# A change to a kernel

A Trainium2 kernel in raw Bass. Each change is traced through the code before it is run; then its result is given, and at the end why.

## The inputs

From the reference program:

~~~python
D_MODEL = 2048
BATCH = 1
SEQ = 256
DEPTH = 1
POOL_WIDTH = D_MODEL // 2
POOL_WINDOWS = (2, 4, 8, 16)
N_POOL_GROUPS = len(POOL_WINDOWS)
POOL_GROUP = POOL_WIDTH // N_POOL_GROUPS
N_Q_HEADS = 16
N_KV_HEADS = 4
GROUP = N_Q_HEADS // N_KV_HEADS
HEAD_DIM = D_MODEL // N_Q_HEADS
NSA_WIDTH = N_Q_HEADS * HEAD_DIM
KV_WIDTH = N_KV_HEADS * HEAD_DIM
CMP_BLOCK = 32
CMP_STRIDE = 16
CMP_HIDDEN = 2 * HEAD_DIM
SEL_BLOCK = 64
N_SEL = 16
WINDOW = 512
Q_BLOCK = 128
ROPE_THETA = 10000.0
EPS = 1e-6
NEG = -1e30
FORCE = 1e6
N_BRANCHES = 2
IN_SPLITS = (POOL_WIDTH, POOL_WIDTH, NSA_WIDTH, KV_WIDTH, KV_WIDTH, KV_WIDTH, KV_WIDTH,
             KV_WIDTH, KV_WIDTH, NSA_WIDTH, 3 * N_Q_HEADS)
D_IN = sum(IN_SPLITS)
CHUNK = 64
N_MEM = 256
N_BRANCH = 3
D_CONV = D_MODEL // 2
CONV_WIDTH = 31
ATTN_HEAD_DIM = 64
D_ATTN = D_MODEL // 2
N_ATTN_HEADS = D_ATTN // ATTN_HEAD_DIM
LEFT_CHUNKS = 8
BAND = LEFT_CHUNKS + 1
MAX_REL = 256
N_MEM_HEADS = 4
D_MEM = D_MODEL // 2
def setup_inputs(seed=0):
    out = dict(first_inputs(seed))
    for name, value in second_inputs(seed + 1).items():
        if name != "x":
            out[name + "_2"] = value
    return out
def setup_inputs(seed=0):
    import zlib
    import numpy as np
    out = dict(_drawn_inputs(seed))
    spreads = {}
    factors = {'cmp_pe_k': 8.0,
     'cmp_w1_k': 2.922,
     'cmp_w2_k': 2.794,
     'cmp_pe_v': 6.514,
     'b_merge': 8.0,
     'mem_norm_g_2': 8.0,
     'gate_b_2': 4.125,
     'conv_b_2': 14.578,
     'conv_ln_b_2': 29.385,
     'rel_bias_2': 25.253,
     'ffn_conv_b_2': 11.954,
     'conv_ln_g_2': 8.0,
     'ffn_norm_g_2': 4.615}
    for name, (base, spread) in spreads.items():
        noise = np.random.default_rng([zlib.crc32(name.encode()), seed]).standard_normal(out[name].shape)
        drawn = base * np.exp(spread * noise) if base else spread * noise
        out[name] = __import__('jax').numpy.asarray(drawn.astype(out[name].dtype))
    for name, factor in factors.items():
        out[name] = (out[name] * factor).astype(out[name].dtype)
    return out
~~~

## The kernel

This version passes the check below. Parts that the changes do not touch are left out, as marked.

~~~python
from contextlib import ExitStack
import numpy as np
import concourse.bass as bass
from concourse import mybir
F32 = mybir.dt.float32
F32R = mybir.dt.float32r
ALU = mybir.AluOpType
ACT = mybir.ActivationFunctionType
AX = mybir.AxisListType
P = 128
T = 256
D = 2048
KD = D // P
POOL_WIDTH = 1024
HEADS, KV_HEADS, HEAD_DIM = 16, 4, 128
KV_WIDTH = KV_HEADS * HEAD_DIM
CMP_BLOCK, CMP_STRIDE = 32, 16
N_CMP = (T - CMP_BLOCK) // CMP_STRIDE + 1
N_BLOCKS = KV_HEADS * N_CMP
N_GATES = 3 * HEADS
EPS = 1e-6
NEG = -1e30
D_CONV, CONV_WIDTH = 1024, 31
D_ATTN, A_HEADS, A_DIM, CHUNK, MAX_REL = 1024, 16, 64, 64, 256
N_MEM, M_HEADS, M_DIM = 256, 4, 256
D_FF = 5632
FFN_TAPS = 3
UNIT = 256
TILE_K = 8
WIDE, WIDE_K = 512, 4
C_UPOOL = 0
C_GPOOL = C_UPOOL + POOL_WIDTH
C_Q = C_GPOOL + POOL_WIDTH
C_KC = C_Q + D
C_VC = C_KC + KV_WIDTH
C_KS = C_VC + KV_WIDTH
C_VS = C_KS + KV_WIDTH
C_KW = C_VS + KV_WIDTH
C_VW = C_KW + KV_WIDTH
C_GNSA = C_VW + KV_WIDTH
# ... lines 41 to 46 left out
C2_QM = C2_V + D_ATTN
# ... lines 48 to 68 left out
        at, n = CONST_AT[name]
# ... lines 70 to 101 left out
SIGNALS = """
    w_hi w_lo w_lo_first tile
    h_sq h_ms norm_col h_apply h_hi h_lo
# ... lines 105 to 117 stand in the diff
    d_const0 d_const d_vec d_xin0 d_xin1 d_xin2 d_xin3 d_raw0 d_raw1 d_raw2 d_w2k d_w2v
# ... lines 119 to 121 left out
SLOTS = 3
# ... lines 123 to 127 left out
def two_blocks(nc, A, out):
    with ExitStack() as ctx:
        S = {name: ctx.enter_context(nc.semaphore(name)) for name in SIGNALS.split()}
        KB = 1024
# ... lines 132 to 135 left out
        def at(name, kb, shape, dt=F32):
            names[0] += 1
            size = 4 * int(np.prod(shape[1:]))
            assert kb * KB + size <= ARENA, (name, kb, size)
            return nc.alloc_sbuf_tensor_at(f"{name}_{names[0]}", shape, dt, offset=base + int(kb * KB)).ap()
# ... lines 141 to 146 stand in the diff
        stats = at("stats", 206.25, [P, 128])
# ... lines 148 to 157 left out
        def halves(bank):
            return bank[:, :].rearrange("p (c t) -> p c t", c=2)
        def pair(x, j):
            return x[:, 2 * j:2 * j + 2, :]
        class Split:
            def __init__(self, name, kb_hi, kb_lo, nk, made, n=T, pad=0):
# ... lines 164 to 179 stand in the diff
        x_rows, out_rows = by_rows(A["x_rows"]), by_rows(out)
        x2_dram = nc.dram_tensor("x2_scratch", (P, 2 * D), F32).ap().rearrange("p (o n) -> p o n", o=2)
        wide_cols = lambda c: slice(c * WIDE, (c + 1) * WIDE)
        x_sb = at("x", RC, [P, KD, T])
        x_squares = at("x_squares", RA, [P, KD, T])
        sq = [at("sq", 184 + 2 * i, [P, 2, T]) for i in range(2)]
        sumsq, rstd = at("sumsq", 188, [P, T]), at("rstd", 189, [P, T])
        h = Split("h", RA, RA + 16, KD, lambda k: ("h_lo", k // 2 + 1))
        q1 = at("q", RB, [P, HEADS, T])
        k_sel, k_win = at("k_sel", RB + 16, [P, KV_HEADS, T]), at("k_win", RB + 20, [P, KV_HEADS, T])
        v_sel, v_win = at("v_sel", RB + 24, [P, 2, KV_WIDTH]), at("v_win", RB + 28, [P, 2, KV_WIDTH])
        raw_c = [at("kc_raw", RC, [P, KV_HEADS, T]), at("vc_raw", RC + 4, [P, KV_HEADS, T])]
        kb = at("kb", RC + 8, [P, CMP_BLOCK, N_BLOCKS])
        kbs = [Split("kb", RD, RD + 8, CMP_BLOCK, lambda k: ("kb_lo", min(k + 2, CMP_BLOCK - 1) // 8 + 1), N_BLOCKS, P - N_BLOCKS)]
        kbs.append(kbs[0].counted(lambda k: ("kb_lo", 5 + min(k + 2, CMP_BLOCK - 1) // 8)))
        evac_tmp = [at("evac_tmp", 168 + 2 * i, [P, 2, T]) for i in range(2)]
        s_buf = [at("scores", 172 + 3.125 * i, [P, 800]) for i in range(2)]
        pt_buf = at("pT", 178.25, [P, 1024])
        kc_t = at("kc", 182.25, [P, KV_HEADS, 16])
# ... lines 199 to 201 left out
        w2_sb = [at("w2k", 190, [P, 2, HEAD_DIM]), at("w2v", 191, [P, 2, HEAD_DIM])]
# ... lines 203 to 209 stand in the diff
        pooled = [Split("pooled", 191.375, 193.375, 2, lambda k: ("pooled_lo", 1))]
# ... lines 211 to 219 left out
        x2_scaled = [at("x2_scaled", (168, 180)[i], [P, 2, WIDE]) for i in range(2)]
        mtmp = [at("merge_tmp", 172 + 4 * i, [P, 2, WIDE]) for i in range(2)]
        msq = [*sq, at("mem_normed", 192, [P, 2, T]), at("mem_normed", 199.5 + 264 * 4 / KB, [P, 2, T])]
        mem_sb = at("mem", RC, [P, KD, T])
        mn = Split("mn", RA, RA + 16, KD, lambda k: ("mn_lo", k // 2 + 1))
        x1 = at("x1", RD, [P, 2, D])
        xn = Split("xn", RB, RB + 16, KD, lambda k: ("turned_lo", KD + k + 1))
        k_mem, v_mem = at("k_mem", RC, [P, 8, T]), at("v_mem", RC + 8, [P, 2, D_ATTN])
        glu = at("glu", RD, [P, 8, PAD + T])
        cy = at("conv_y", RA + 24, [P, 8, T])
        yc = Split("yc", RX, RX + 8, 8, lambda k: ("yc_lo", k // 2 + 1))
# ... lines 231 to 241 left out
        qm = at("q_mem", RA + 8, [P, 8, T])
# ... lines 243 to 257 left out
        units, tiles, FIRST, LAST = [], [], {}, {}
        uses = []
        def unit(name, i, w, rows, col, moving, form="channel", n=UNIT):
            nk = (rows[1] - rows[0]) // P
            view = (w.rearrange("p (k n) -> p k n", n=n) if form == "narrow"
                    else w[rows[0]:rows[1], col:col + n].rearrange("(k p) n -> p k n", p=P))
            step = {UNIT: TILE_K, WIDE: WIDE_K}.get(n, nk)
            FIRST[name, i] = len(tiles)
            for a in range(0, nk, step):
                tiles.append((view[:, a:min(a + step, nk), :], len(units), a))
            LAST[name, i] = len(tiles) - 1
            units.append((name, i, moving, form, n, len(uses)))
            uses.extend((len(units) - 1, o) for o in range(2 if n == WIDE or form == "joint" else 1))
        w_in, w_in2, rows = A["w_in"], A["w_in_2"], (0, D)
        w1 = [A["cmp_w1_" + s].rearrange("l d f -> (l d) f") for s in "kv"]
        for s, col in enumerate((C_KC, C_VC)):
# ... lines 274 to 280 stand in the diff
        unit("gates", 0, A["w_gates"], rows, 0, h, "narrow", N_GATES)
# ... lines 282 to 293 stand in the diff
                unit("mix", 3, A["pool_mix"][3], (0, UNIT), 0, pooled[3])
            unit("ya", c, A["w_pool_out"], (0, POOL_WIDTH), c * WIDE, ypool, "token", WIDE)
# ... lines 296 to 308 stand in the diff
            unit("glu_a", j, w_in2, rows, C2_A + j * UNIT, xn)
# ... lines 310 to 314 left out
        for u in range(2):
            unit("v2", u, w_in2, rows, C2_V + u * WIDE, xn, "token", WIDE)
# ... lines 317 to 323 stand in the diff
        for c in range(4):
# ... lines 325 to 332 left out
        before = [("h_ms", 0), ("h_std", 0), ("split", 0), ("h_apply", 0), ("split", 1), ("h_apply", 1), ("split", 2),
                  ("h_apply", 2), ("h_apply", 3)]
        beside = [[] for _ in range(N_TILES)]
        def place(tile, name, i):
            beside[tile].append((name, i))
        for s, t in enumerate((LAST["raw", 1], LAST["cmp", 0])):
# ... lines 339 to 341 left out
            c = LAST["cmp", s]
# ... lines 343 to 348 stand in the diff
            t = LAST["rope", 11] + 4 * hd
# ... lines 350 to 391 left out
        steps = []
# ... lines 393 to 430 left out
        def lo_ready(t):
# ... lines 432 to 437 stand in the diff
            return 2 * n + o + 1 if n < 4 else 8 + 2 * (2 * (n - 4) + o + 1)
        def released(u, o):
            name, i = units[u][:2]
# ... lines 441 to 464 stand in the diff
# ... lines 465 to 469 left out
        def wide_bank(name, i, o):
            u = units[[u[:2] for u in units].index((name, i))]
            return main[(u[5] + o) % 3], ("tile", tile_done(name, i)) if o else ("half", wide.index((name, i)) + 1)
        block = ctx.enter_context(nc.Block())
        def parts_of(t):
            src = tiles[t][0]
            nk, n = src.shape[1], src.shape[2]
            return [buf[t % SLOTS][:, 0:nk * n].rearrange("p (k n) -> p k n", n=n) for buf in (raw, w_hi, w_lo)]
        @block.sync
        def _(e):
            for j in range(4):
                e.dma_start(x_sb[:, 4 * j:4 * j + 4, :], xT[:, 4 * j:4 * j + 4, :]).then_inc(S[f"d_xin{j}"], 16)
            e.dma_start(vecs, A["vecs"]).then_inc(S["d_vec"], 16)
# ... lines 483 to 495 left out
        def _(e):
            held = {}
            def chunk_there(moving, k):
                name, v = moving.made(k)
                if held.get(name, 0) < v:
                    e.wait_ge(S[name], v)
                    held[name] = v
            def three(dst, first, a, b, c, d):
                e.matmul(dst, a, b, start=first, stop=True, skip_group_check=True)
                e.matmul(dst, a, d, start=False, stop=True, skip_group_check=True)
                return e.matmul(dst, c, b, start=False, stop=True, skip_group_check=True)
            def work(t):
                _, u, a = tiles[t]
                name, i, mv, form, n, use = units[u]
                bank = main[use % 3]
                src, hi, lo = parts_of(t)
                nk = src.shape[1]
# ... lines 513 to 521 left out
# ... lines 522 to 544 stand in the diff
                    bank, tok = main[(use + o) % 3], slice(o * P, (o + 1) * P)
# ... lines 546 to 555 left out
            def joint_work(t, name, i, mv, use, hi, lo, nk, a):
                for o in range(2):
                    bank, cols = main[(use + o) % 3], slice(o * P, (o + 1) * P)
                    if o and a == 0:
                        for sig, v in released(*uses[use - 2]):
# ... lines 561 to 567 stand in the diff
                    elif t == LAST[name, i]:
                        m.then_inc(S["half"], 1)
            def h_ms(_):
# ... lines 571 to 719 left out
            def h2_val(hd):
# ... lines 721 to 726 left out
                else:
                    e.wait_ge(S["turned_lo"], 2 * KD)
# ... lines 729 to 739 stand in the diff
# ... lines 740 to 752 left out
            def hm_val(m):
                e.wait_ge(S["hm_pt"], m + 1)
# ... lines 755 to 761 stand in the diff
# ... lines 762 to 764 left out
            steps = {"h_ms": h_ms, "hid": hid_turn, "kc_mm": kc_mm, "vc_mm": vc_mm, "gate_turn": gate_turn, "h1_score": h1_score,
# ... lines 766 to 776 left out
            for o in range(2):
                for t in range(N_TILES - SLOTS, N_TILES):
                    _, u, a = tiles[t]
                    name, i, mv, form, n, use = units[u]
                    src, hi, lo = parts_of(t)
# ... lines 782 to 784 left out
        def _(e):
            def split(t):
                src, hi, _ = parts_of(t)
                e.wait_ge(S[f"d_raw{t % SLOTS}"], 16 * (t // SLOTS + 1))
                if t >= SLOTS:
                    e.wait_ge(S["tile"], t - SLOTS + 1)
                e.activation(hi, src, ACT.Copy).then_inc(S["w_hi"], 1)
            def preload_sqrt(_):
# ... lines 793 to 804 stand in the diff
                    e.wait_ge(S[full], count)
                    e.activation(dst[:, o, :], bank[:, :], ACT.Copy).then_inc(S[sig], 1)
            def v_out(i):
                wide_out("v_tok", i, (v_sel, v_win)[i], "v_tok")
# ... lines 809 to 827 stand in the diff
                e.activation(pooled[g].hi, pu, ACT.Copy).then_inc(S["pooled_hi"], 1)
# ... lines 829 to 833 left out
            def gate0_out(c):
                for o in range(2):
                    e.wait_ge(S["g0_add"], 2 * c + o + 1)
                    e.activation(th1[:, o, :], th1[:, o, :], ACT.Tanh, scale=0.5).then_inc(S["g0_tanh"], 1)
            def gate1_out(c):
                for o in range(2):
# ... lines 840 to 851 stand in the diff
                    e.activation(pair(of.hi, 2 * c + b), turned_bank(c, b), ACT.Copy).then_inc(S["turned_hi"], 2)
# ... lines 853 to 857 left out
            def m2_hi(c):
                if c == 0:
# ... lines 860 to 868 stand in the diff
                    e.wait_ge(S["glu_done"], j)
                e.activation(a_buf, z, ACT.Copy, scale=0.5).then_inc(S["a_copy"], 1)
            def g_out(j, z):
# ... lines 872 to 882 left out
            def gt_out(n):
# ... lines 884 to 893 stand in the diff
                    e.wait_ge(S[full], count)
# ... lines 895 to 897 left out
            def ff_taps(n):
                j, which = n // 2, n % 2
                dst = (fv, fg)[which][j % 2]
# ... lines 901 to 1200 left out
        def _(e):
            def split(t):
                src, hi, lo = parts_of(t)
                if t < SLOTS:
                    return
                e.wait_ge(S["w_hi"], t + 1)
                e.tensor_tensor(lo, src, hi.bitcast(F32), ALU.subtract).then_inc(S["w_lo"], 1)
# ... lines 1208 to 1214 stand in the diff
                sin = const("sin").unsqueeze(1).broadcast_to([P, 2, T])
# ... lines 1216 to 1242 stand in the diff
                        e.wait_ge(S["up_dve"], n)
                    e.tensor_tensor(dst[:, :, d:], src[:, :, d:], src[:, :, :T - d], ALU.add).then_inc(S["up_dve"], 1)
                    e.tensor_copy(dst[:, :, 0:d], src[:, :, 0:d]).then_inc(S["up_dve"], 1)
                    n += 2
                    src = dst
                rc = const("rcnt")[:, 16 * g:16 * g + 16].unsqueeze(1).broadcast_to([P, 2, 16])
                e.wait_ge(S["up_dve"], n)
                e.tensor_tensor(src[:, :, 0:16], src[:, :, 0:16], rc, ALU.mult).then_inc(S["up_dve"], 1)
                e.scalar_tensor_tensor(pu[:, :, 16:], src[:, :, 16:], 1.0 / w, pu[:, :, 16:], ALU.mult, ALU.subtract).then_inc(S["up_dve"], 1)
                e.wait_ge(S["up_dve"], n + 1)
                e.tensor_tensor(pu[:, :, 0:16], src[:, :, 0:16], pu[:, :, 0:16], ALU.subtract).then_inc(S["up_dve"], 1)
# ... lines 1254 to 1259 stand in the diff
                    k = 2 * g + c
# ... lines 1261 to 1272 left out
            def gate1_out(c):
                e.wait_ge(S["d_gate"], 32 * 5)
# ... lines 1275 to 1282 stand in the diff
                e.wait_ge(S["h1_out"], 2 * c + 2)
                e.tensor_tensor(o, o, th, ALU.mult).then_inc(S["gn_dve"], 1)
# ... lines 1285 to 1299 left out
                    e.tensor_tensor(pair(of.lo, 2 * c + b), turned_bank(c, b), v, ALU.subtract).then_inc(S["turned_lo"], 2)
# ... lines 1301 to 1322 left out
                    e.tensor_tensor(th2[:, o, :], wide_full("gt", n, o), th2[:, o, :], ALU.add).then_inc(S["gt_add"], 1)
# ... lines 1324 to 1330 left out
                        e.scalar_tensor_tensor(m, th, 1.0, z, ALU.add, ALU.mult).then_inc(S["y_dve"], 1)
                    else:
                        e.scalar_tensor_tensor(th, th, 1.0, z, ALU.add, ALU.mult).then_inc(S["y_dve"], 1)
                        e.wait_ge(S["y_dve"], y_count(n, o) - 1)
                        e.scalar_tensor_tensor(m, m, 0.5 if br == 1 else 1.0, th, ALU.mult, ALU.add).then_inc(S["y_dve"], 1)
# ... lines 1336 to 1338 left out
                    e.scalar_tensor_tensor(hres[:, o, wide_cols(c)], wide_full("wo", c, o), 0.5, x2r[c % 2][:, o, :], ALU.mult,
                                           ALU.add).then_inc(S["h_done"], 1)
# ... lines 1341 to 1347 left out
                    e.tensor_tensor(fz[n % 2][:, o, :], wide_bank("ff", n, o)[0][:, 0:T], fr[n % 2][:, o, :],
                                    ALU.add).then_inc(S["ff_add"], 1)
# ... lines 1350 to 1373 left out
            def row_rstd_of(n, rows_, squares, before_):
                e.wait_ge(S["row_sq"], squares)
                e.tensor_reduce(row_sum[n][:, rows_], row_sums[n][:, rows_, :], AX.X, ALU.add).then_inc(S["tn_sum"], 1)
                e.wait_ge(S["tn_std"], before_ + 1)
# ... lines 1378 to 1384 stand in the diff
                for j in range(8):
# ... lines 1386 to 1390 left out
                        e.tensor_tensor(pair(x_squares, j), pair(x_sb, j), pair(x_sb, j), ALU.mult).then_inc(S["h_ms"], 1)
                        n += 1
                        e.wait_ge(S["h_ms"], n)
                    e.tensor_tensor(a, a, b, ALU.add).then_inc(S["h_ms"], 1)
                    n += 1
            def h_std(_):
# ... lines 1397 to 1535 left out
                e.tensor_reduce(sumsq, cy.rearrange("p k t -> p t k"), AX.X, ALU.add).then_inc(S["cv_sum"], 1)
# ... lines 1537 to 1541 left out
                    e.scalar_tensor_tensor(v, mean, -1.0 / D_CONV, v, ALU.mult, ALU.add).then_inc(S["cv_center"], 1)
            def cv_sum2(_):
                e.wait_ge(S["cv_sq"], 1)
                e.tensor_reduce(sumsq, glu[:, :, 0:T].rearrange("p k t -> p t k"), AX.X, ALU.add).then_inc(S["cv_sum"], 1)
# ... lines 1546 to 1551 left out
                    e.tensor_tensor(v, v, rstd.unsqueeze(1).broadcast_to([P, 4, T]), ALU.mult).then_inc(S["cv_scale"], 1)
# ... lines 1553 to 1555 left out
                e.scalar_tensor_tensor(v, ln_tmp[j % 2], 1.0, v, ALU.add, ALU.mult).then_inc(S["cv_silu"], 1)
# ... lines 1557 to 1623 left out
            def fn_gain(c):
                if c == 0:
                    e.wait_ge(S["d_gain"], 16 * 5)
                for o in range(2):
# ... lines 1628 to 1634 stand in the diff
# ... lines 1635 to 1654 left out
        def _(e):
# ... lines 1656 to 1676 left out
                    e.tensor_tensor(pair(mn.lo, j), msq[j % 4], pair(mn.hi, j).bitcast(F32), ALU.subtract).then_inc(S["mn_lo"], 1)
# ... lines 1678 to 1688 left out
            def ff_out(n):
# ... lines 1690 to 1693 left out
                e.tensor_tensor(z, z, rstd.unsqueeze(1).broadcast_to([P, 2, T]), ALU.mult).then_inc(S["ff_z"], 1)
            steps = {"split": split, "kb_add": kb_add, "h1_coef": h1_coef, "mn_split": nm_apply, "glu_pad": glu_pad,
                     "h2_bias": h2_bias}
            pad_from = CMP_BLOCK * N_BLOCKS
            e.memset(kbs[0].flat_hi[:, pad_from:].bitcast(F32), 0.0).then_inc(S["kb_pad"], 1)
            e.memset(kbs[0].flat_lo[:, pad_from:].bitcast(F32), 0.0).then_inc(S["kb_pad"], 1)
            for name, i in before:
                if name in steps:
                    steps[name](i)
# ... lines 1703 to 1718 left out
    parts = {
        "norm_w": chunks(layer("norm_w")), "pool_scale": chunks(layer("pool_scale")),
        "pe_k": layer("cmp_pe_k").T, "pe_v": layer("cmp_pe_v").T,
        "mix_norm": chunks(layer("mix_norm_g_2")), "mem_norm": chunks(layer("mem_norm_g_2")),
        "conv_w": taps(layer("conv_w_2")), "conv_b": chunks(layer("conv_b_2")),
        "ln_g": chunks(layer("conv_ln_g_2")), "ln_b": chunks(layer("conv_ln_b_2")),
# ... lines 1725 to 1748 left out
    got = run(nc, [arrays], core_ids=[0]).results[0]["out"]
    return np.ascontiguousarray(got)[None]
~~~

## The check

Each version is built for the chip and then run in the instruction-level simulator with its race detector on. The run must end, and the outputs must be finite and agree with the reference within bounds. A version can fail by a data race, a semaphore race, a deadlock, NaN or inf, wrong values, a read of memory that it has not written, or a refusal by the build. The simulator fills memory that was never written with NaN and refuses most reads of bytes that still belong to an earlier tile.

## Change 1, to the kernel above

~~~diff
--- before.py
+++ after.py
@@ -105,13 +105,13 @@
     raw rope_swap rope_dve v_tok half kb_add kb_pad kb_hi kb_lo cmp_tanh cmp_rows cmp_turn hid w2_mm kc_sw kc_dve vc
     gate_tanh gate_rows gate_turn gate6
     h1_score h1_mask h1_exp h1_coef h1_p h1_flip h1_pt_act h1_pt_dve h1_val h1_out
-    gp_tanh gp_done up_copy up_dve pooled_hi pooled_lo mix_dve ypool_hi ypool_lo
+    gp_tanh gp_done up_dve pooled_hi pooled_lo mix_dve ypool_hi ypool_lo
     g0_add g0_tanh ya_done g1_add g1_tanh gn_tanh gn_dve o_hi o_lo yb_dve x1_done
     std rstd nm_sq nm_add nm_apply mn_hi mn_lo turn row_sq tn_sum tn_std tn_rstd x2_done x2_scaled turned_hi turned_lo
     mkv a_copy gl_tanh glu_done glu_pad qkv2
-    cv_first cv_tap cv_sum cv_center cv_sq cv_scale cv_gain cv_tanh cv_silu yc_hi yc_lo
+    right joined cv_first cv_tap cv_sum cv_center cv_sq cv_scale cv_gain cv_tanh cv_silu yc_hi yc_lo
     h2_bias h2_score h2_mask h2_exp h2_prob h2_flip h2_pt h2_val h2_out
-    gt_add gt_tanh y_dve qm ao_hi ao_lo
+    gt_add gt_tanh y_dve ao_hi ao_lo
     hm_score hm_max hm_exp hm_prob hm_flip hm_pt hm_val hm_out mo_hi mo_lo
     h_done ff_right ff_add ff_z ff_id ff_tap ff_tanh ff_gate gated_hi gated_lo down
     fn_gain fn_out_dve fn_out_act
@@ -141,6 +141,7 @@
         raw = [at("w_raw", 8 * i, [P, TILE_K * UNIT]) for i in range(SLOTS)]
         w_hi = [at("w_hi", 24 + 8 * i, [P, TILE_K * UNIT], F32R) for i in range(SLOTS)]
         w_lo = [at("w_lo", 48 + 8 * i, [P, TILE_K * UNIT], F32R) for i in range(SLOTS)]
+        w_parts = at("w_parts", 24, [P, 2, SLOTS, TILE_K * UNIT], F32R)
         RB, RA, RC, RD, RX = 72, 104, 136, 152, 168
         vecs = at("vecs", 195.5, [P, NVEC])
         consts = at("consts", 199.5, [P, NCONST])
@@ -164,16 +165,22 @@
                 self.flat_hi = at(name + "_hi", kb_hi, [P, nk * n + pad], F32R)
                 self.flat_lo = at(name + "_lo", kb_lo, [P, nk * n + pad], F32R)
                 self.hi, self.lo = (f[:, 0:nk * n].rearrange("p (k n) -> p k n", n=n) for f in (self.flat_hi, self.flat_lo))
-                self.made = made
+                self.whole = at(name + "_parts", kb_hi, [P, 2, int(kb_lo - kb_hi) * KB // 4], F32R) if kb_lo - kb_hi < 32 else None
+                self.made, self.n = made, n
+            def parts(self, k):
+                return self.whole[:, :, k * self.n:(k + 1) * self.n]
             def counted(self, made):
                 again = Split.__new__(Split)
                 again.flat_hi, again.flat_lo, again.hi, again.lo, again.made = self.flat_hi, self.flat_lo, self.hi, self.lo, made
+                again.whole, again.n = self.whole, self.n
                 return again
         class Joint:
             def __init__(self, name, kb, nk, made):
                 self.both = at(name, kb, [P, nk, 2 * T], F32R)
                 self.hi, self.lo = self.both[:, :, 0:T], self.both[:, :, T:]
                 self.made = made
+            def parts(self, k):
+                return halves(self.both[:, k, :])
         chunked = lambda ap: ap.rearrange("(k p) t -> p k t", p=P)
         xT, memT = chunked(A["x"]), chunked(A["mem"])
         by_rows = lambda ap: ap.rearrange("(o p) n -> p o n", p=P)
@@ -203,7 +210,12 @@
         kc_raw2, kc_sw = at("kc2", 192, [P, KV_HEADS, N_CMP]), at("kcsw", 192.25, [P, KV_HEADS, N_CMP])
         hid_rows = at("hid_rows", 192.5, [N_BLOCKS, T])
         gate_rows = at("gate_rows", 193.5, [N_GATES, T])
+        gate_part = at("gate_part", 172, [N_GATES, T])
         cmp_th = at("cmp_tanh", 194.5, [N_BLOCKS, T])
+        rights = {"rope": at("right", 186, [P, 2, T]), "gpool": at("right", RC + 8, [P, 2, T]), "mk": at("right", RC + 14, [P, 2, T]),
+                  "qm": at("right", RA + 24, [P, 2, T])}
+        rights["upool"], rights["gnsa"] = rights["gpool"], rights["rope"]
+        gn_z = [at("gate_nsa", 190 + 2 * i, [P, 2, T]) for i in range(2)]
         pgate = at("pool_gate", RC, [P, 8, T])
         pu = at("pool_u", 185.375, [P, 2, T])
         pp = [at("pool_sum", 187.375 + 2 * i, [P, 2, T]) for i in range(2)]
@@ -274,7 +286,7 @@
             for u in range(2):
                 unit("raw", 2 * s + u, w_in, rows, col + u * UNIT, h)
         for i in range(4):
-            unit("rope", i, w_in, rows, (C_KS, C_KW)[i // 2] + i % 2 * UNIT, h)
+            unit("rope", i, w_in, rows, (C_KS, C_KW)[i // 2] + i % 2 * UNIT, h, "joint")
         unit("cmp", 0, w1[0], (0, CMP_BLOCK * HEAD_DIM), 0, kbs[0], "blocks")
         for i in range(2):
             unit("v_tok", i, w_in, rows, (C_VS, C_VW)[i], h, "token", WIDE)
@@ -282,12 +294,12 @@
         for u in range(8):
             if u == 1:
                 unit("cmp", 1, w1[1], (0, CMP_BLOCK * HEAD_DIM), 0, kbs[1], "blocks")
-            unit("rope", 4 + u, w_in, rows, C_Q + u * UNIT, h)
+            unit("rope", 4 + u, w_in, rows, C_Q + u * UNIT, h, "joint")
         for j in range(4):
-            unit("gpool", j, w_in, rows, C_GPOOL + j * UNIT, h)
+            unit("gpool", j, w_in, rows, C_GPOOL + j * UNIT, h, "joint")
             if j >= 1:
                 unit("mix", j - 1, A["pool_mix"][j - 1], (0, UNIT), 0, pooled[j - 1])
-            unit("upool", j, w_in, rows, C_UPOOL + j * UNIT, h)
+            unit("upool", j, w_in, rows, C_UPOOL + j * UNIT, h, "joint")
         for c in range(4):
             unit("gate0", c, A["w_merge"], rows, c * WIDE, h, "token", WIDE)
             if c == 0:
@@ -296,13 +308,13 @@
         for c in range(4):
             unit("gate1", c, A["w_merge"], rows, D + c * WIDE, h, "token", WIDE)
         for c in range(8):
-            unit("gnsa", c, w_in, rows, C_GNSA + c * UNIT, h)
+            unit("gnsa", c, w_in, rows, C_GNSA + c * UNIT, h, "joint")
         for c in range(4):
             unit("yb", c, A["w_nsa_out"], rows, c * WIDE, o_split, "token", WIDE)
         for c in range(4):
             unit("wout", c, A["w_out"], rows, c * WIDE, merged, "token", WIDE)
         for u in range(4):
-            unit("mk", u, A["w_mem_kv"], rows, u * UNIT, mn)
+            unit("mk", u, A["w_mem_kv"], rows, u * UNIT, mn, "joint")
         for u in range(2):
             unit("mv", u, A["w_mem_kv"], rows, D_ATTN + u * WIDE, mn, "token", WIDE)
         for j in range(4):
@@ -317,7 +329,7 @@
         for br, (w, moving) in enumerate(((A["w_conv_out"], yc), (A["w_attn_out"], ao), (A["w_mem_out"], mo))):
             if br == 1:
                 for u in range(4):
-                    unit("qm", u, w_in2, rows, C2_QM + u * UNIT, xn)
+                    unit("qm", u, w_in2, rows, C2_QM + u * UNIT, xn, "joint")
             for c in range(4):
                 unit("gt", 4 * br + c, w_in2, rows, C2_GATES + br * D + c * WIDE, xn, "token", WIDE)
                 unit("y", 4 * br + c, w, (0, 1024), c * WIDE, moving, "token", WIDE)
@@ -343,6 +355,8 @@
             place(c + 1, "hid", s)
             place(c + 2, "kc_mm" if s == 0 else "vc_mm", 0)
             place(c + 3, "kc" if s == 0 else "vc", 0)
+        for i in range(12):
+            place(LAST["rope", i] + 1, "rope_turn", i)
         place(LAST["gates", 0] + 1, "gate_turn", 0)
         place(LAST["gates", 0] + 2, "gate_place", 0)
         for hd in range(HEADS):
@@ -432,6 +446,9 @@
             return ("w_lo_first", t + 1) if t < SLOTS else ("w_lo", t - SLOTS + 1)
         def tile_done(name, i):
             return LAST[name, i] + 1
+        SUMS = [u[:2] for u in units if u[3] in ("joint", "blocks", "narrow") and u[0] != "ff"]
+        def joined(name, i):
+            return 2 * SUMS.index((name, i)) + 2
         def up_base(g):
             return sum(2 * (f + 1) + 3 for f in range(g))
         def y_count(n, o=1):
@@ -441,24 +458,21 @@
             if name == "v_tok":
                 return [("v_tok", 2 * i + o + 1)]
             if name == "mv":
-                return [("mkv", 2 * i + o + 5)]
+                return [("mkv", 2 * i + o + 1)]
             if name == "v2":
                 return [("qkv2", 2 * i + o + 9)]
             if name in ("ff", "wout", "wo", "down", "gate0", "ya", "gate1", "gt"):
                 return [({"ff": "ff_add", "wout": "x1_done", "wo": "h_done", "down": "down", "gate0": "g0_add", "ya": "ya_done",
                           "gate1": "g1_add", "gt": "gt_add"}[name], 2 * i + o + 1)]
-            if name == "rope":
-                return [("rope_swap", i + 1), ("rope_dve", 3 * i + 1)]
+            if (name, i) in SUMS:
+                return [("joined", joined(name, i) - (2 if name in ("cmp", "gates") else 1) + o)]
             if name == "y":
                 return [("y_dve", y_count(i, o) - (1 if i >= 4 else 0))]
             if name == "yb":
                 return [("yb_dve", 4 * i + 2 * o + 1)]
             return [{
-                "raw": ("raw", i + 1), "cmp": ("cmp_rows", i + 1), "gates": ("gate_tanh", 1),
-                "gpool": ("gp_done", i + 1), "upool": ("up_copy", i + 1), "mix": ("mix_dve", 2 * i + 2),
-                "gnsa": ("gn_dve", 2 * i + 1), "mk": ("mkv", i + 1),
+                "raw": ("raw", i + 1), "mix": ("mix_dve", 2 * i + 2),
                 "glu_a": ("a_copy", i + 1), "glu_g": ("gl_tanh", i + 1), "q2": ("qkv2", i + 1), "k2": ("qkv2", i + 5),
-                "qm": ("qm", i + 1),
             }[name]]
         def bank_of(name, i):
             return main[units[[u[:2] for u in units].index((name, i))][5] % 3], tile_done(name, i)
@@ -522,23 +536,24 @@
                 if form == "joint":
                     joint_work(t, name, i, mv, use, hi, lo, nk, a)
                     return
-                for o in range(1 if form in ("blocks", "narrow") else 2):
+                if form in ("blocks", "narrow"):
+                    for kk in range(nk):
+                        k = a + kk
+                        chunk_there(mv, k)
+                        if form == "blocks":
+                            rows_, cols_ = mv.whole[:, :, k * N_BLOCKS:k * N_BLOCKS + 64], w_parts[:, :, t % SLOTS, kk * n:(kk + 1) * n]
+                        else:
+                            rows_, cols_ = w_parts[:, :, t % SLOTS, kk * n:kk * n + 64], mv.parts(k)
+                        m = e.matmul(halves(bank), rows_, cols_, start=k == 0, stop=True, skip_group_check=True)
+                    m.then_inc(S["tile"], 1)
+                    return
+                for o in range(2):
                     for kk in range(nk):
                         k = a + kk
                         first = a == 0 and o == 0 and kk == 0
                         chunk_there(mv, k)
-                        if form == "channel":
-                            cols = slice(o * P, (o + 1) * P)
-                            m = three(bank[:, o * T:(o + 1) * T], first, hi[:, kk, cols], mv.hi[:, k, :], lo[:, kk, cols], mv.lo[:, k, :])
-                        elif form == "token":
-                            tok = slice(o * P, (o + 1) * P)
-                            m = three(bank[:, o * T:o * T + n], first, mv.hi[:, k, tok], hi[:, kk, 0:n], mv.lo[:, k, tok], lo[:, kk, 0:n])
-                        elif form == "blocks":
-                            w = slice(k * N_BLOCKS, k * N_BLOCKS + P)
-                            m = three(bank[:, 0:T], first, mv.flat_hi[:, w], hi[:, kk, :], mv.flat_lo[:, w], lo[:, kk, :])
-                        else:
-                            w = slice(kk * n, kk * n + P)
-                            m = three(bank[:, 0:T], first, w_hi[t % SLOTS][:, w], mv.hi[:, k, :], w_lo[t % SLOTS][:, w], mv.lo[:, k, :])
+                        cols = slice(o * P, (o + 1) * P)
+                        m = three(bank[:, o * T:(o + 1) * T], first, hi[:, kk, cols], mv.hi[:, k, :], lo[:, kk, cols], mv.lo[:, k, :])
                 m.then_inc(S["tile"], 1)
             def wide_work(t, name, i, mv, use, hi, lo, nk, a, both=(0, 1)):
                 for o in both:
@@ -561,7 +576,8 @@
                             e.wait_ge(S[sig], v)
                     for kk in range(nk):
                         chunk_there(mv, a + kk)
-                        e.matmul(bank[:, :], hi[:, kk, cols], mv.both[:, a + kk, :], start=a + kk == 0, stop=True, skip_group_check=True)
+                        e.matmul(halves(bank), hi[:, kk, cols], mv.parts(a + kk), start=a + kk == 0, stop=True, skip_group_check=True)
+                    for kk in range(nk):
                         m = e.matmul(bank[:, T:], lo[:, kk, cols], mv.hi[:, a + kk, :], start=False, stop=True, skip_group_check=True)
                     if o:
                         m.then_inc(S["tile"], 1)
@@ -729,11 +745,11 @@
                 e.matmul(OB[r:r + 64, 0:T], v2[:, 0, c], pt[:, 0:T], start=True, stop=False, skip_group_check=True)
                 e.matmul(OB[r:r + 64, P:T], v2[:, 1, c], pt[:, T:], start=False, stop=True, skip_group_check=True).then_inc(S["h2_val"], 1)
             def hm_score(m):
-                e.wait_ge(S["qm"], m + 1)
+                e.wait_ge(S["joined"], joined("qm", m))
                 if m:
                     e.wait_ge(S["hm_exp"], m)
                 else:
-                    e.wait_ge(S["mkv"], 4)
+                    e.wait_ge(S["joined"], joined("mk", 3))
                     e.wait_ge(S["h2_mask"], 3 * A_HEADS)
                 for qt in range(2):
                     for i in range(2):
@@ -755,7 +771,7 @@
                 if m:
                     e.wait_ge(S["hm_out"], m)
                 else:
-                    e.wait_ge(S["mkv"], 8)
+                    e.wait_ge(S["mkv"], 4)
                     e.wait_ge(S["h2_out"], A_HEADS)
                 for i in range(2):
                     for kt in range(2):
@@ -793,12 +809,24 @@
                 e.activation(stats[:, 120:121], eps, ACT.Sqrt)
             def raw_out(i, z):
                 e.activation(pair(raw_c[i // 2], i % 2), z, ACT.Copy).then_inc(S["raw"], 1)
-            def rope_out(i, z):
-                sw = evac_tmp[i % 2]
+            def right_out(name, i):
+                n = SUMS.index((name, i))
+                for o in range(2):
+                    bank, (full, count) = wide_bank(name, i, o)
+                    e.wait_ge(S[full], count)
+                    if n:
+                        e.wait_ge(S["joined"], 2 * n)
+                    e.copy(rights[name][:, o, :], bank[:, T:]).then_inc(S["right"], 1)
+            def rope_out(i):
+                sw, x = evac_tmp[i % 2], pair((k_sel, k_win)[i // 2], i % 2) if i < 4 else pair(q1, i - 4)
+                if i == 0:
+                    e.wait_ge(S["h_lo"], 8)
+                right_out("rope", i)
                 if i >= 2:
                     e.wait_ge(S["rope_dve"], 3 * (i - 1))
-                e.copy(sw[0:64, :, :], z[64:128, :, :])
-                e.copy(sw[64:128, :, :], z[0:64, :, :]).then_inc(S["rope_swap"], 1)
+                e.wait_ge(S["joined"], joined("rope", i))
+                e.copy(sw[0:64, :, :], x[64:128, :, :])
+                e.copy(sw[64:128, :, :], x[0:64, :, :]).then_inc(S["rope_swap"], 1)
             def wide_out(name, i, dst, sig):
                 for o in range(2):
                     bank, (full, count) = wide_bank(name, i, o)
@@ -809,19 +837,28 @@
             def cmp_out(i, z):
                 if i:
                     e.wait_ge(S["cmp_rows"], i)
-                e.activation(cmp_th, z[0:N_BLOCKS, 0, :], ACT.Tanh, scale=0.5).then_inc(S["cmp_tanh"], 1)
+                    e.wait_ge(S["cmp_turn"], i)
+                e.copy(hid_rows, z[0:N_BLOCKS, 1, :]).then_inc(S["right"], 1)
+                e.copy(cmp_th, z[64:64 + N_BLOCKS, 0, :]).then_inc(S["right"], 1)
+                e.wait_ge(S["joined"], joined("cmp", i))
+                e.activation(cmp_th, hid_rows, ACT.Tanh, scale=0.5).then_inc(S["cmp_tanh"], 1)
             def gates_out(i, z):
-                e.activation(gate_rows, z[0:N_GATES, 0, :], ACT.Tanh, scale=0.5).then_inc(S["gate_tanh"], 1)
-            def gpool_out(j, z):
+                e.copy(gate_rows, z[0:N_GATES, 1, :]).then_inc(S["right"], 1)
+                e.copy(gate_part, z[64:64 + N_GATES, 0, :]).then_inc(S["right"], 1)
+                e.wait_ge(S["joined"], joined("gates", 0))
+                e.activation(gate_rows, gate_rows, ACT.Tanh, scale=0.5).then_inc(S["gate_tanh"], 1)
+            def gpool_out(j):
+                if j == 0:
+                    e.wait_ge(S["kb_lo"], 8)
+                right_out("gpool", j)
                 if j < 2:
                     e.wait_ge(S["rope_dve"], 36)
                 else:
                     e.wait_ge(S["gp_done"], j - 1)
-                e.activation(evac_tmp[j % 2], z, ACT.Tanh, scale=0.5).then_inc(S["gp_tanh"], 1)
-            def upool_out(g, z):
-                if g:
-                    e.wait_ge(S["pooled_lo"], g)
-                e.copy(pu, z).then_inc(S["up_copy"], 1)
+                e.wait_ge(S["joined"], joined("gpool", j))
+                e.activation(evac_tmp[j % 2], pair(pgate, j), ACT.Tanh, scale=0.5).then_inc(S["gp_tanh"], 1)
+            def upool_out(g):
+                right_out("upool", g)
                 e.wait_ge(S["up_dve"], up_base(g + 1))
                 if g:
                     e.wait_ge(S["tile"], tile_done("mix", g - 1))
@@ -840,12 +877,16 @@
                     v = gm1[:, o, wide_cols(c)]
                     e.wait_ge(S["g1_add"], 2 * c + o + 1)
                     e.activation(v, v, ACT.Tanh, scale=0.5).then_inc(S["g1_tanh"], 1)
-            def gnsa_out(c, z):
+            def gnsa_out(c):
+                if c == 0:
+                    e.wait_ge(S["ypool_lo"], 4)
+                right_out("gnsa", c)
                 if c < 2:
                     e.wait_ge(S["ya_done"], 8)
                 else:
                     e.wait_ge(S["gn_dve"], 2 * (c - 1))
-                e.activation(evac_tmp[c % 2], z, ACT.Tanh, scale=0.5).then_inc(S["gn_tanh"], 1)
+                e.wait_ge(S["joined"], joined("gnsa", c))
+                e.activation(evac_tmp[c % 2], gn_z[c % 2], ACT.Tanh, scale=0.5).then_inc(S["gn_tanh"], 1)
             def pair_hi(of, c, group):
                 e.wait_ge(S["turn"], group + 1)
                 for b in range(2):
@@ -860,9 +901,13 @@
                     e.wait_ge(S["mo_lo"], 4)
                     e.wait_ge(S["tile"], tile_done("y", 7))
                 pair_hi(m2_split, c, 8 + c)
-            def mk_out(u, z):
-                e.activation(pair(k_mem, u), z, ACT.Copy).then_inc(S["mkv"], 1)
+            def mk_out(u):
+                if u == 0:
+                    e.wait_ge(S["nm_apply"], 16)
+                right_out("mk", u)
             def mv_out(u):
+                if u == 0:
+                    e.wait_ge(S["joined"], joined("mk", 3))
                 wide_out("mv", u, v_mem[:, :, u * WIDE:(u + 1) * WIDE], "mkv")
             def a_out(j, z):
                 if j:
@@ -884,10 +929,10 @@
                 for o in range(2):
                     e.wait_ge(S["gt_add"], 2 * n + o + 1)
                     e.activation(th2[:, o, :], th2[:, o, :], ACT.Tanh, scale=0.5).then_inc(S["gt_tanh"], 1)
-            def qm_out(u, z):
+            def qm_out(u):
                 if u == 0:
-                    e.wait_ge(S["h2_val"], A_HEADS)
-                e.copy(pair(qm, u), z).then_inc(S["qm"], 1)
+                    e.wait_ge(S["yc_lo"], 4)
+                right_out("qm", u)
             def ff_out(n):
                 for o in range(2):
                     bank, (full, count) = wide_bank("ff", n, o)
@@ -1208,7 +1253,18 @@
             def lo_part(of, j, src, hi_sig, lo_sig, count):
                 e.wait_ge(S[hi_sig], count)
                 e.tensor_tensor(pair(of.lo, j), src, pair(of.hi, j).bitcast(F32), ALU.subtract).then_inc(S[lo_sig], 1)
-            def rope_out(i, z):
+            def join(name, i, dst):
+                for o in range(2):
+                    e.wait_ge(S["right"], joined(name, i) - 1 + o)
+                    e.tensor_tensor(dst[:, o, :], wide_bank(name, i, o)[0][:, 0:T], rights[name][:, o, :], ALU.add).then_inc(S["joined"], 1)
+            def join_rows(name, i, z, dst, low, n):
+                e.wait_ge(S["right"], joined(name, i))
+                e.tensor_tensor(dst, z[0:n, 0, :], dst, ALU.add).then_inc(S["joined"], 1)
+                e.wait_ge(S["joined"], joined(name, i) - 1)
+                e.tensor_tensor(dst, dst, low, ALU.add).then_inc(S["joined"], 1)
+            def rope_out(i):
+                join("rope", i, pair((k_sel, k_win)[i // 2], i % 2) if i < 4 else pair(q1, i - 4))
+            def rope_turn(i):
                 dst = pair((k_sel, k_win)[i // 2], i % 2) if i < 4 else pair(q1, i - 4)
                 sw = evac_tmp[i % 2]
                 cos = const("cos").unsqueeze(1).broadcast_to([P, 2, T])
@@ -1216,27 +1272,31 @@
                 e.wait_ge(S["rope_swap"], i + 1)
                 if i == 0:
                     e.wait_ge(S["d_const"], 16)
-                e.tensor_tensor(dst, z, cos, ALU.mult).then_inc(S["rope_dve"], 1)
+                e.tensor_tensor(dst, dst, cos, ALU.mult).then_inc(S["rope_dve"], 1)
                 e.tensor_tensor(sw, sw, sin, ALU.mult).then_inc(S["rope_dve"], 1)
                 e.wait_ge(S["rope_dve"], 3 * i + 2)
                 e.tensor_tensor(dst, dst, sw, ALU.add).then_inc(S["rope_dve"], 1)
             def cmp_out(i, z):
+                join_rows("cmp", i, z, hid_rows, cmp_th, N_BLOCKS)
                 e.wait_ge(S["cmp_tanh"], i + 1)
-                if i:
-                    e.wait_ge(S["cmp_turn"], 1)
-                e.scalar_tensor_tensor(hid_rows, cmp_th, 1.0, z[0:N_BLOCKS, 0, :], ALU.add, ALU.mult).then_inc(S["cmp_rows"], 1)
+                e.scalar_tensor_tensor(hid_rows, cmp_th, 1.0, hid_rows, ALU.add, ALU.mult).then_inc(S["cmp_rows"], 1)
             def gates_out(i, z):
+                join_rows("gates", i, z, gate_rows, gate_part, N_GATES)
                 e.wait_ge(S["gate_tanh"], 1)
                 e.tensor_scalar(gate_rows, gate_rows, 0.5, 0.5, ALU.mult, ALU.add).then_inc(S["gate_rows"], 1)
-            def gpool_out(j, z):
-                e.wait_ge(S["gp_tanh"], j + 1)
+            def gpool_out(j):
                 if j == 0:
                     e.wait_ge(S["kb_add"], 2 * CMP_BLOCK)
-                e.scalar_tensor_tensor(pair(pgate, j), evac_tmp[j % 2], 1.0, z, ALU.add, ALU.mult).then_inc(S["gp_done"], 1)
-            def upool_out(g, z):
+                join("gpool", j, pair(pgate, j))
+                e.wait_ge(S["gp_tanh"], j + 1)
+                e.scalar_tensor_tensor(pair(pgate, j), evac_tmp[j % 2], 1.0, pair(pgate, j), ALU.add, ALU.mult).then_inc(S["gp_done"], 1)
+            def upool_out(g):
                 w, n = 2 << g, up_base(g)
                 src = pu
-                e.wait_ge(S["up_copy"], g + 1)
+                if g:
+                    e.wait_ge(S["pooled_lo"], g)
+                join("upool", g, pu)
+                e.wait_ge(S["joined"], joined("upool", g))
                 for i in range(g + 1):
                     d, dst = 1 << i, pp[i % 2]
                     if i:
@@ -1254,6 +1314,14 @@
                 e.wait_ge(S["up_dve"], n + 3)
                 e.wait_ge(S["pooled_hi"], g + 1)
                 e.tensor_tensor(pooled[g].lo, pu, pooled[g].hi.bitcast(F32), ALU.subtract).then_inc(S["pooled_lo"], 1)
+            def mk_out(u):
+                if u == 0:
+                    e.wait_ge(S["nm_apply"], 16)
+                join("mk", u, pair(k_mem, u))
+            def qm_out(u):
+                if u == 0:
+                    e.wait_ge(S["h2_val"], A_HEADS)
+                join("qm", u, pair(qm, u))
             def mix_out(g, z):
                 e.wait_ge(S["tile"], tile_done("mix", g))
                 for c in range(2):
@@ -1275,8 +1343,14 @@
                 for o in range(2):
                     v = gm1[:, o, wide_cols(c)]
                     e.tensor_tensor(v, wide_full("gate1", c, o), v, ALU.add).then_inc(S["g1_add"], 1)
-            def gnsa_out(c, z):
-                th, o = evac_tmp[c % 2], pair(q1, c)
+            def gnsa_out(c):
+                th, z, o = evac_tmp[c % 2], gn_z[c % 2], pair(q1, c)
+                if c == 0:
+                    e.wait_ge(S["tile"], tile_done("mix", 3))
+                    e.wait_ge(S["ypool_lo"], 4)
+                if c >= 2:
+                    e.wait_ge(S["gn_dve"], 2 * (c - 1))
+                join("gnsa", c, z)
                 e.wait_ge(S["gn_tanh"], c + 1)
                 e.scalar_tensor_tensor(th, th, 1.0, z, ALU.add, ALU.mult).then_inc(S["gn_dve"], 1)
                 e.wait_ge(S["gn_dve"], 2 * c + 1)
@@ -1378,7 +1452,7 @@
                 e.reciprocal(row_rstd[n][:, rows_], row_std[n][:, rows_]).then_inc(S["tn_rstd"], 1)
             evac = {"rope": rope_out, "cmp": cmp_out, "gates": gates_out, "gpool": gpool_out, "upool": upool_out, "mix": mix_out,
                     "gate0": gate0_out, "ya": ya_out, "gate1": gate1_out, "gnsa": gnsa_out, "yb": yb_out, "wout": wout_out,
-                    "glu_g": g_out, "gt": gt_out, "y": y_out, "wo": wo_out,
+                    "glu_g": g_out, "gt": gt_out, "y": y_out, "wo": wo_out, "mk": mk_out, "qm": qm_out,
                     "ff": ff_out, "down": down_out}
             def h_ms(_):
                 n = 0
@@ -1628,7 +1702,7 @@
                     v = hres[:, o, wide_cols(c)]
                     e.wait_ge(S["row_sq"], 24 + 2 * c + o + 1)
                     e.tensor_tensor(v, v, gain_2[c], ALU.mult).then_inc(S["fn_gain"], 1)
-            steps = {"split": split, "h_ms": h_ms, "h_std": h_std, "h_apply": h_apply, "kb_split": kb_split, "kc": kc,
+            steps = {"split": split, "h_ms": h_ms, "h_std": h_std, "h_apply": h_apply, "kb_split": kb_split, "kc": kc, "rope_turn": rope_turn,
                      "gate_place": gate_place, "h1_mask": h1_mask, "h1_coef": h1_coef, "h1_pt": h1_pt, "o_split": o_lo, "nm_ms": nm_ms,
                      "nm_std": nm_std, "nm_apply": nm_apply, "cv_taps": cv_taps, "cv_sum": cv_sum, "cv_center": cv_center,
                      "cv_sum2": cv_sum2, "cv_std": cv_std, "cv_silu": cv_silu, "cv_silu2": cv_silu2, "h2_score": h2_mask,
~~~

### Trace

1. The diff, in order.
 - Signals: `up_copy` and `qm` go; `right` and `joined` arrive.
 - `w_parts` views the hi and lo slots at 24 KiB. `Split.whole`/`parts` view a hi/lo pair.
 - New buffers: `gate_part` (172), `rights` (186, RC+8, RC+14, RA+24), `gn_z` (190, 192).
 - rope, gpool, upool, gnsa, mk and qm become "joint", two banks each.
 - `rope_turn` is placed one tile after each rope unit.
 - `SUMS`, `joined` and `released` change. PE forms "blocks" and "narrow" use one matmul per chunk, and the joint loop is reordered.
 - ACT copies right halves; DVE adds them. `mkv` counts drop from 8 to 4.

2. Are the views exact? `w_parts` is [P,2,3,2048]: part stride 6144 words = 24 KiB, slot stride 8 KiB. Slot s hi is 24+8s and lo is 48+8s, matching `w_hi` and `w_lo`. For `h`, (16 KiB)/4 = 4096 words = 16*256, so `parts(15)` ends at 4096. For `kbs`, N_CMP = 15 and N_BLOCKS = 60; the pair is 8 KiB = 2048 words apart. The last window is 1860:1924, inside the 1988 allocated words, with 1920 onward zeroed by the `kb_pad` memsets in both halves. Chunk k reads four columns of chunk k+1, and `made` already waits for k+2.

3. Blocks arithmetic. Stationary columns are 64 hi and 64 lo; the moving operand is 256 hi and 256 lo, 512 in all, one bank. Rows 0–59 hold hi*hi in half 0 and hi*lo in half 1; rows 64–123 hold lo*hi in half 0. The join takes `z[0:60,0]`, `z[0:60,1]` and `z[64:124,0]`: the same three products. `start=k == 0` clears the whole bank once. Narrow: rows 0–47 and 64–111, likewise. Its last window is 720:784, beyond 768, but the slot held full 2048-word tiles earlier, and those columns feed only unread rows 48–63 and 112–127.

4. Joint arithmetic. `hi` times `mv.parts` fills both halves; `lo` times `mv.hi` adds to the right half. The start matmul precedes all lo matmuls in its bank, so `has_written` is set there. Left plus right gives the full sum. `m` comes from the second loop, the last matmul of the tile, and TensorE matmuls complete in order, as the Trainium skill's TensorE page states.

5. Does ACT meet DVE in one bank? `join` waits `right >= joined-1+o`, or 2n+1+o, posted by the copy of that same bank. First trip, rope 0: 1 and 2. cmp 0 is index 4, so `join_rows` waits 10, both ACT copies. For the joint forms PE waits on `joined` 2n+1+o, after both reads. No two engines overlap, which matters since the skill's PSUM page says even two reads collide.

6. The release of cmp and gates reads `joined(name, i) - 2 + o`. `uses` gives these forms only o = 0, so cmp 0 releases at 10-2 = 8, which is rope 3's total and precedes its own join. Is this a race? The bank is reused three uses on: v_tok 0 takes two uses and v_tok 1 the third, at tile c+5. PE has `hid` placed at c+1; it transposes `hid_rows`, finished under `cmp_rows`, which follows every read of the bank. For cmp 1, rope 5 covers c+1 and c+2 and rope 6 begins at c+3; `hid` again stands at c+1. For gates, rope 4 covers +1 and +2, cmp 1 takes the bank at +3, and `gate_turn` is at +1. The wait lines inside those two steps are left out, but each consumes the DVE result, so its data wait orders the reuse.

7. rope on ACT and DVE. ACT copies the right halves, waits `joined`, swaps from x into sw, and posts `rope_swap`. DVE `rope_turn` waits `rope_swap >= i+1` before overwriting dst in place, so the swap reads are over. sw reuse at i=2 waits 3, which is turn 0 complete; at i=11 it waits 30, which is turn 9 complete. DVE has issued those turns before join i, so no cycle appears. The PE step near `LAST["rope", 11]` has its waits left out.

8. cmp and gates rows. At i=1 ACT waits `cmp_rows` 1 and `cmp_turn` 1 before overwriting `cmp_th` and `hid_rows`. The tanh into `cmp_th` waits for the second join, which read it. The second add waits `joined-1`, closing the same-engine read. `gate_part` at 172–173 lies in the scores buffer, first used at the heads, after gates. Inputs at partition 64 with output at 0 are the kind of shift the swap copy uses, with one PSUM operand each.

9. Buffers of `rights`. 186–188 covers `sq[1]`; ACT waits `h_lo` 8. RC+8 covers `kb`; ACT waits `kb_lo` 8, all splits of both sides. `pu` (185.375–187.375) meets the rope right half; DVE writes it after `rope_swap` 12 has been seen, which itself follows rope 11's join. gnsa again uses 186 after `ypool_lo` 4.

10. upool. DVE waits `pooled_lo >= g` before rewriting `pu`, and that subtract had waited `pooled_hi`, so ACT's read is over. `joined("upool", g)` is awaited before the shifted adds. `up_dve` still counts 2(g+1)+3. gpool writes `pgate` after `kb_add` 64, then tanh, then the in-place product after `gp_tanh`.

11. gnsa. `gn_z` covers 190–194, on top of pooled storage; the join waits mix 3's tile and `ypool_lo` 4. Reuse at c=2 waits `gn_dve` 2, the product that followed ACT's tanh of c=0. At c=7 the wait is 12, all of c=5.

12. mk and qm. The mk right half at 150–152 is the end of `v_mem` and of `mem`. ACT waits `nm_apply` 16, and `mv_out(0)` waits for mk 3's join before writing `v_mem`. The number of `nm_apply` increments is left out. `mkv` now receives 4, matching `hm_val` and `2*i+o+1`. The qm right half lies on `conv_y`, waits `yc_lo` 4, and `qm` itself waits `h2_val` 16. `hm_score` waits joins of qm m and mk 3. Other tenants of RC+8 and RA+24 are in left-out lines.

13. Dispatch. The one-argument evacuations match the wide ones, including joint `ff`, which already uses `wide_bank`. The `wide` list and the dispatcher are left out.

14. Weighing. Nothing printed leads to a certain fault. The riskiest access is PE's rewrite of the cmp bank under a release value that is one too low; the `place(c + 1, "hid", s)` step ahead of it, and `gate_turn` for gates, order it. Hidden counts and tenants leave some doubt. The forecast is a pass.

Verdict before the run: it passes the check (chance of passing: 72 in 100).

### Result

The version was refused by the build.

~~~text
AssertionError: matmul: the stationary operand (lhsT) lowers to [[4096, 128], [2048, 2], [1, 64]], which must be a [K, M] pattern with exactly one free dimension (got 3 dims including the partition dim); slice or rearrange lhsT so its free dims merge (the compiler back end: "RHS AP can only have one free dimension")
  line 1822, in kernel: two_blocks(nc, aps, out)
  line 509, in two_blocks: @block.tensor
  line 789, in _: work(t)
  line 547, in work: m = e.matmul(halves(bank), rows_, cols_, start=k == 0, stop=True, skip_group_check=True)
~~~

## Trying a fix

The build refuses the stationary operand of the blocks matmul. `mv.whole` of `kbs` has a row of 2*2048 = 4096 words, and its window `k * N_BLOCKS:k * N_BLOCKS + 64` gives [2048, 2] and [1, 64]. The two steps cannot merge, while a stationary operand takes one free dimension. The narrow line has the same slip: parts 6144 words apart. The moving operands pass, since the joint rope tiles were built earlier. Each chunk therefore needs hi against both moving parts, then lo against the moving hi into the right half, as `joint_work` does. The old windows of width P serve. Rows 64 onward then hold no lo product, so their copies and the second add must go, with both counts kept at two per unit. The release value of `cmp` and `gates`, before their own join, is corrected too.

~~~diff
--- before.py
+++ after.py
@@ -211,5 +211,4 @@
         hid_rows = at("hid_rows", 192.5, [N_BLOCKS, T])
         gate_rows = at("gate_rows", 193.5, [N_GATES, T])
-        gate_part = at("gate_part", 172, [N_GATES, T])
         cmp_th = at("cmp_tanh", 194.5, [N_BLOCKS, T])
         rights = {"rope": at("right", 186, [P, 2, T]), "gpool": at("right", RC + 8, [P, 2, T]), "mk": at("right", RC + 14, [P, 2, T]),
@@ -466,5 +465,5 @@
                           "gate1": "g1_add", "gt": "gt_add"}[name], 2 * i + o + 1)]
             if (name, i) in SUMS:
-                return [("joined", joined(name, i) - (2 if name in ("cmp", "gates") else 1) + o)]
+                return [("joined", joined(name, i) - 1 + o)]
             if name == "y":
                 return [("y_dve", y_count(i, o) - (1 if i >= 4 else 0))]
@@ -542,8 +541,13 @@
                         chunk_there(mv, k)
                         if form == "blocks":
-                            rows_, cols_ = mv.whole[:, :, k * N_BLOCKS:k * N_BLOCKS + 64], w_parts[:, :, t % SLOTS, kk * n:(kk + 1) * n]
+                            w = slice(k * N_BLOCKS, k * N_BLOCKS + P)
+                            rows_, low_ = mv.flat_hi[:, w], mv.flat_lo[:, w]
+                            cols_, top_ = w_parts[:, :, t % SLOTS, kk * n:(kk + 1) * n], hi[:, kk, :]
                         else:
-                            rows_, cols_ = w_parts[:, :, t % SLOTS, kk * n:kk * n + 64], mv.parts(k)
-                        m = e.matmul(halves(bank), rows_, cols_, start=k == 0, stop=True, skip_group_check=True)
+                            w = slice(kk * n, kk * n + P)
+                            rows_, low_ = w_hi[t % SLOTS][:, w], w_lo[t % SLOTS][:, w]
+                            cols_, top_ = mv.parts(k), mv.hi[:, k, :]
+                        e.matmul(halves(bank), rows_, cols_, start=k == 0, stop=True, skip_group_check=True)
+                        m = e.matmul(bank[:, T:], low_, top_, start=False, stop=True, skip_group_check=True)
                     m.then_inc(S["tile"], 1)
                     return
@@ -839,11 +843,9 @@
                     e.wait_ge(S["cmp_rows"], i)
                     e.wait_ge(S["cmp_turn"], i)
-                e.copy(hid_rows, z[0:N_BLOCKS, 1, :]).then_inc(S["right"], 1)
-                e.copy(cmp_th, z[64:64 + N_BLOCKS, 0, :]).then_inc(S["right"], 1)
+                e.copy(hid_rows, z[0:N_BLOCKS, 1, :]).then_inc(S["right"], 2)
                 e.wait_ge(S["joined"], joined("cmp", i))
                 e.activation(cmp_th, hid_rows, ACT.Tanh, scale=0.5).then_inc(S["cmp_tanh"], 1)
             def gates_out(i, z):
-                e.copy(gate_rows, z[0:N_GATES, 1, :]).then_inc(S["right"], 1)
-                e.copy(gate_part, z[64:64 + N_GATES, 0, :]).then_inc(S["right"], 1)
+                e.copy(gate_rows, z[0:N_GATES, 1, :]).then_inc(S["right"], 2)
                 e.wait_ge(S["joined"], joined("gates", 0))
                 e.activation(gate_rows, gate_rows, ACT.Tanh, scale=0.5).then_inc(S["gate_tanh"], 1)
@@ -1258,9 +1260,7 @@
                     e.wait_ge(S["right"], joined(name, i) - 1 + o)
                     e.tensor_tensor(dst[:, o, :], wide_bank(name, i, o)[0][:, 0:T], rights[name][:, o, :], ALU.add).then_inc(S["joined"], 1)
-            def join_rows(name, i, z, dst, low, n):
+            def join_rows(name, i, z, dst, n):
                 e.wait_ge(S["right"], joined(name, i))
-                e.tensor_tensor(dst, z[0:n, 0, :], dst, ALU.add).then_inc(S["joined"], 1)
-                e.wait_ge(S["joined"], joined(name, i) - 1)
-                e.tensor_tensor(dst, dst, low, ALU.add).then_inc(S["joined"], 1)
+                e.tensor_tensor(dst, z[0:n, 0, :], dst, ALU.add).then_inc(S["joined"], 2)
             def rope_out(i):
                 join("rope", i, pair((k_sel, k_win)[i // 2], i % 2) if i < 4 else pair(q1, i - 4))
@@ -1278,9 +1278,9 @@
                 e.tensor_tensor(dst, dst, sw, ALU.add).then_inc(S["rope_dve"], 1)
             def cmp_out(i, z):
-                join_rows("cmp", i, z, hid_rows, cmp_th, N_BLOCKS)
+                join_rows("cmp", i, z, hid_rows, N_BLOCKS)
                 e.wait_ge(S["cmp_tanh"], i + 1)
                 e.scalar_tensor_tensor(hid_rows, cmp_th, 1.0, hid_rows, ALU.add, ALU.mult).then_inc(S["cmp_rows"], 1)
             def gates_out(i, z):
-                join_rows("gates", i, z, gate_rows, gate_part, N_GATES)
+                join_rows("gates", i, z, gate_rows, N_GATES)
                 e.wait_ge(S["gate_tanh"], 1)
                 e.tensor_scalar(gate_rows, gate_rows, 0.5, 0.5, ALU.mult, ALU.add).then_inc(S["gate_rows"], 1)
~~~

Every stationary operand is now one contiguous window of 128 columns, inside `flat_hi`, `flat_lo` or a weight slot. Left plus right still gives the three products, and `right` and `joined` advance by two per unit, so later values hold. New risk is small: PE waits for the join three uses on, which no DVE step should hold back. The larger doubt is what the refusal hid: later units, reused buffers and left-out waits have not yet been run. Chance of passing: 66 in 100.

The patched version read memory that it had not written, or went out of bounds.

~~~text
RuntimeError: Attempt to read data for sbuf tensor h_parts_22_70 (id: 28) accessed memory that's potentially conflicting with
  - h_hi_20_68 (line 140, 
~~~

### A second try, on top of the first

The first cause held: the kernel now builds, and a second fault shows. The simulator refuses a read of `h_parts_22_70`, since its bytes conflict with `h_hi_20_68`; the rest is cut. `Split` allocates `flat_hi`, `flat_lo` and `whole` as three tensors over the same bytes. The splits write `hi` and `lo`, while PE reads `parts(k)` through `whole`, a tensor that nothing wrote. So the shared bytes still belong to `h_hi`, and likely also `h_lo`. The change's `whole` line set this off, and `w_parts` over `w_hi` and `w_lo` is the same slip. Writers and readers must use one tensor, as `Joint` does with `both`. Adjoining pairs get one allocation with both parts sliced from it, which covers `h`, `mn` and `xn`; `kbs` needs no joint view now and stays separate.

~~~diff
--- before.py
+++ after.py
@@ -140,7 +140,6 @@
             return nc.alloc_sbuf_tensor_at(f"{name}_{names[0]}", shape, dt, offset=base + int(kb * KB)).ap()
         raw = [at("w_raw", 8 * i, [P, TILE_K * UNIT]) for i in range(SLOTS)]
-        w_hi = [at("w_hi", 24 + 8 * i, [P, TILE_K * UNIT], F32R) for i in range(SLOTS)]
-        w_lo = [at("w_lo", 48 + 8 * i, [P, TILE_K * UNIT], F32R) for i in range(SLOTS)]
         w_parts = at("w_parts", 24, [P, 2, SLOTS, TILE_K * UNIT], F32R)
+        w_hi, w_lo = ([w_parts[:, part, i, :] for i in range(SLOTS)] for part in range(2))
         RB, RA, RC, RD, RX = 72, 104, 136, 152, 168
         vecs = at("vecs", 195.5, [P, NVEC])
@@ -163,8 +162,12 @@
         class Split:
             def __init__(self, name, kb_hi, kb_lo, nk, made, n=T, pad=0):
-                self.flat_hi = at(name + "_hi", kb_hi, [P, nk * n + pad], F32R)
-                self.flat_lo = at(name + "_lo", kb_lo, [P, nk * n + pad], F32R)
+                if pad == 0 and (kb_lo - kb_hi) * KB == 4 * nk * n:
+                    self.whole = at(name + "_parts", kb_hi, [P, 2, nk * n], F32R)
+                    self.flat_hi, self.flat_lo = self.whole[:, 0, :], self.whole[:, 1, :]
+                else:
+                    self.whole = None
+                    self.flat_hi = at(name + "_hi", kb_hi, [P, nk * n + pad], F32R)
+                    self.flat_lo = at(name + "_lo", kb_lo, [P, nk * n + pad], F32R)
                 self.hi, self.lo = (f[:, 0:nk * n].rearrange("p (k n) -> p k n", n=n) for f in (self.flat_hi, self.flat_lo))
-                self.whole = at(name + "_parts", kb_hi, [P, 2, int(kb_lo - kb_hi) * KB // 4], F32R) if kb_lo - kb_hi < 32 else None
                 self.made, self.n = made, n
             def parts(self, k):
~~~

For `h`, `mn` and `xn` the spacing is 16 KiB and 16 * 256 words fill it, so hi, lo and `parts(k)` become slices of one tensor at unchanged addresses; the weight slots likewise. Every printed paired read then names the tensor that was written. Counts and waits do not move. The risk lies in left-out users of these buffers and in races that the early stop hid: the run had reached only a read of `h`. Chance of passing: 68 in 100.

The patched version passed the check.

The run confirms that the patch cures both faults for the check; the patched version was not run on a chip. It gives up the stacked 64 hi and 64 lo columns: `blocks` and `narrow` now take two matmuls per chunk and one add, not one matmul and two adds. The new release value was tested only with the rest; the trace had argued that `hid` and `gate_turn` already order the reuse, though their wait lines are left out, so its need is not proven.

## Why change 1 failed

An lhsT may have exactly one free dimension, a rule that the build's message gives and attributes to the compiler back end. A total of 128 columns is not enough. Before the change both forms passed `three` a contiguous window of P columns from one hi or one lo tensor, so each stationary operand met the rule. The two-part pattern now stays on the moving side.

The refusal hid a second fault. In the simulator an equal address is not enough: for most reads, bytes written through one allocated tensor may not be read through another one laid over them. Before the change PE read `h` and the weight slots through the same tensors that had been written. `Joint` keeps that rule by slicing `hi`, `lo` and `parts` from `both`. The last patch does the same for adjoining splits and for the weight slots. The addresses, the instructions and the waits stay the same, so this part only satisfies the simulator's record of which tensor owns the bytes. The printed message names only `h`; that `w_parts` would have been refused as well is inferred.

On a chip. The build refuses this version, so no program exists and nothing reaches a chip.

The trace in hindsight. Step 3 went wrong: "Stationary columns are 64 hi and 64 lo". It counted the columns and the product rows but never wrote out the access pattern that lhsT would have. Step 2 had already printed the needed number, that the pair is "2048 words apart". Step 3 passed the narrow operand too, with the word "likewise".

Step 2 asked whether the views are exact and answered by addresses, "matching `w_hi` and `w_lo`". It did not ask which allocated tensor was written and which one was read. That question finds the second fault. Step 14 then named the bank release as the riskiest access and neither of these. Its sentence "Nothing printed leads to a certain fault" was false, since the printed operand of the blocks matmul is the one that the build refuses.

The release value of 8 in step 6, below the first add at 9, was a suspicion that the trace closed through `hid` and `gate_turn`. The patched version waits for 9, which the single add satisfies by posting 10. Neither run's failure concerned it.

To carry over. When a change gives a matmul a new view as its stationary operand, write out the lowered [step, count] pairs and check that the free dims merge into one. The moving operand in the same call may keep two free dims, so check the two operands separately. Then, for this simulator, check that each new view that is read, stationary or moving, is sliced from the tensor that the writers use, not allocated a second time over the bytes that they wrote.
